# A change to a kernel

A Trainium2 kernel in Tile. Each change is traced through the code before it is run; then its result is given, and at the end why.

## The inputs

From the reference program:

~~~python
D_MODEL = 1024
BATCH = 1
SEQ = 256
DEPTH = 2
CHUNK = 64
Q_BLOCK = 128
P_DIM = 256
MLA_HEADS = 8
MLA_NOPE = 64
MLA_ROPE = 32
MLA_V = 64
Q_LORA = 256
KV_LORA = 256
ROPE_BASE = 10000.0
SB_HEADS = 8
SB_DIM = 64
FOX_HEADS = 16
FOX_DIM = 64
D_FF = ((-(-8 * D_MODEL // 3)) + 255) // 256 * 256
DEEPNORM_ALPHA = (2.0 * DEPTH) ** 0.25
DEEPNORM_BETA = (8.0 * DEPTH) ** -0.25
N_EVEN = (DEPTH + 1) // 2
N_ODD = DEPTH // 2
IN_A = Q_LORA + KV_LORA + MLA_ROPE
IN_B = 3 * SB_HEADS * SB_DIM
IN_C = 3 * FOX_HEADS * FOX_DIM + FOX_HEADS
MIX_A = MLA_HEADS * MLA_V + SB_HEADS * SB_DIM
MIX_C = FOX_HEADS * FOX_DIM
DEPTH_2 = 1
D_MIX = D_MODEL
RET_HEADS = 4
RET_DK = 128
RET_DV = 128
RET_CHUNK = 128
NSA_HEADS = 8
NSA_KV_GROUPS = 2
NSA_HPG = NSA_HEADS // NSA_KV_GROUPS
NSA_DH = 64
CMP_LEN = 32
CMP_STRIDE = 16
CMP_HID = 256
SEL_BLOCK = 64
SEL_TOPN = 16
WINDOW = 512
FORCED_SCORE = 1e9
ROPE_THETA = 10000.0
PEER_HEADS = 8
PEER_NKEYS = 128
PEER_TOPK = 16
PEER_DQ = 256
def setup_inputs(seed=0):
    out = dict(first_inputs(seed))
    for name, value in second_inputs(seed + 1).items():
        if name != "x":
            out[name + "_2"] = value
    return out
def setup_inputs(seed=0):
    import zlib
    import numpy as np
    out = dict(_drawn_inputs(seed))
    spreads = {}
    factors = {'a_q_norm': 8.0,
     'a_kv_norm': 8.0,
     'ple_b_gate': 8.0,
     'b_ada_2': 3.448,
     'g_norm_mix_2': 8.0,
     'pe_cmp_k_2': 8.0,
     'pe_cmp_v_2': 8.0,
     'w_cmp_k1_2': 3.569,
     'b_cmp_k1_2': 8.0,
     'w_cmp_k2_2': 3.546,
     'b_cmp_v1_2': 40.966,
     'g_norm_ffn_2': 7.647,
     'g_norm_final_2': 7.789}
    for name, (base, spread) in spreads.items():
        noise = np.random.default_rng([zlib.crc32(name.encode()), seed]).standard_normal(out[name].shape)
        drawn = base * np.exp(spread * noise) if base else spread * noise
        out[name] = __import__('jax').numpy.asarray(drawn.astype(out[name].dtype))
    for name, factor in factors.items():
        out[name] = (out[name] * factor).astype(out[name].dtype)
    return out
~~~

## The kernel

This version passes the check below. Parts that the changes do not touch are left out, as marked.

~~~python
import math
from contextlib import ExitStack
import numpy as np
import concourse.bass as bass
import concourse.tile as tile
from concourse import mybir
from concourse.ap import dram_disjoint_views
F32 = mybir.dt.float32
F32R = mybir.dt.float32r
BF = mybir.dt.bfloat16
U32 = mybir.dt.uint32
I32 = mybir.dt.int32
AF = mybir.ActivationFunctionType
ALU = mybir.AluOpType
AX = mybir.AxisListType
PSUM = bass.MemoryType.PSUM
DRAM = bass.MemoryType.DRAM
NEG = -1e30
# ... lines 19 to 25 stand in the diff
DFF = 2816
NF = DFF // 128
W2C = [4, 4, 4, 4, 4, 2]
A_GROUPS = [352, 352, 352]
C_GROUPS = [400, 384, 256]
M_GROUPS = [384, 408, 512, 512, 512, 512, 512]
VEC = {}
_n = 0
for _k, _w in (("ln1g0", 8), ("ln1b0", 8), ("ln2g0", 8), ("ln2b0", 8), ("ln1g1", 8), ("ln1b1", 8),
               ("ln2g1", 8), ("ln2b1", 8), ("qn", 2), ("kvn", 2), ("gmix", 8), ("gffn", 8),
               ("bada", 48), ("c", 8), ("pek", 16), ("pev", 16)):
    VEC[_k] = (_n, _w)
    _n += _w
NVEC = _n
ROWS = ["ln1g0", "ln1b0", "ln2g0", "ln2b0", "pleb0", "ln1g1", "ln1b1", "ln2g1", "ln2b1", "pleb1",
        "bga1", "bga2", "gfin", "misc"]
CON = {}
CON_W = {}
for _c, _items in (("conP", (("ident", 128), ("ones", 128), ("iota", 128))),
                   ("con0", (("chunk", 128), ("pastT", 128), ("past01", 128), ("negtri", 128), ("mlatab", 256),
                             ("mlac", 64), ("mlas", 64))),
                   ("con1", (("causal", 128), ("cumu", 256), ("foxab", 4))),
                   ("conM", (("causal2", 128), ("retc", 256), ("rets", 256), ("nsac", 128), ("nsas", 128),
                             ("dmat", 1024), ("cmask", 32), ("csel", 8), ("cblk", 512), ("fold", 32)))):
    _n = 0
    for _k, _w in _items:
        CON[_k] = (_c, _n, _w)
        _n += _w
    CON_W[_c] = _n
def constants():
    f = np.float32
    out = {c: np.zeros((128, n), f) for c, n in CON_W.items()}
    def put(k, a):
        c, o, w = CON[k]
        a = np.asarray(a, f)
        out[c][:a.shape[0], o:o + w] = a.reshape(a.shape[0], w)
    i = np.arange(128)
    put("ident", np.eye(128))
    put("ones", np.ones((128, 128)))
    for k in ("causal", "causal2"):
        put(k, np.where(i[None, :] <= i[:, None], 0.0, NEG))
    put("chunk", np.where(i[None, :] // 64 <= i[:, None] // 64, 0.0, NEG))
    past = i[:, None] < i[None, :]
    put("pastT", np.where(past, 0.0, NEG))
    put("past01", past)
    put("negtri", -(i[:, None] >= i[None, :]).astype(f))
    put("cumu", np.arange(128)[:, None] <= np.arange(256)[None, :])
    def rope(dim):
        inv = (1.0 / (f(10000.0) ** (np.arange(0, dim, 2, dtype=f) / f(dim)))).astype(f)
        ang = (np.arange(256, dtype=f)[:, None] * inv[None, :]).astype(f)
        return np.cos(ang), np.sin(ang)
    def tok(a):
        return a.reshape(2, 128, -1).transpose(1, 0, 2)
    c, s = rope(32)
    put("mlac", tok(np.concatenate([c, c], 1)))
    put("mlas", tok(np.concatenate([-s, s], 1)))
    put("mlatab", np.concatenate([np.ones((64, 256)), c.T, c.T, -s.T, s.T], 0))
    c, s = rope(128)
    put("retc", tok(np.concatenate([c, c], 1)))
    put("rets", tok(np.concatenate([-s, s], 1)))
    c, s = rope(64)
    put("nsac", tok(np.concatenate([c, c], 1)))
    put("nsas", tok(np.concatenate([-s, s], 1)))
    dm = np.zeros((128, 4, 256))
    d = np.arange(256)[None, :] - np.arange(128)[:, None]
    for h in range(4):
        lg = np.log1p(-(2.0 ** (-5.0 - h)))
        dm[:, h] = np.where(d >= 0, np.exp(np.where(d >= 0, d, 0) * lg), 0.0) * 128.0 ** -0.5
    put("dmat", dm)
    put("iota", np.broadcast_to(i, (128, 128)))
    ab = np.zeros((32, 4))
    ab[0::2] = [0.0, 1.0, -8.0, 0.0]
    ab[1::2] = [8.0, 0.0, 0.0, 1.0]
    put("foxab", ab)
    t = np.arange(256).reshape(2, 128).T
    n = np.arange(16)
    cm = np.where((16 * n + 31 <= t[:, :, None]) & (n < 15), 0.0, NEG)
    put("cmask", cm)
    put("fold", i[:, None] % 32 == np.arange(32)[None, :])
    put("csel", i[:, None] // 16 == np.arange(8)[None, :])
# ... lines 106 to 124 left out
def prep(z):
# ... lines 126 to 157 left out
    for l in range(2):
# ... lines 159 to 162 left out
        for h in range(2):
            k = 0
            for i, n in enumerate(W2C):
# ... lines 166 to 178 left out
    for i, a in enumerate([np.concatenate([kc, ks, kw], 1), np.concatenate([vc, vs, vw, gt.reshape(D, 24)], 1), nq, rq, rk, rv, rg]):
# ... lines 180 to 191 left out
    o["up"] = np.ascontiguousarray(z["peer_up_2"][0])
# ... lines 193 to 199 left out
        for nm in ("ln1", "ln2"):
# ... lines 201 to 213 left out
        for nm in ("ln1", "ln2"):
# ... lines 215 to 227 left out
def build(tc, nc, I, out, dbg=None):
    P = 128
    es = ExitStack()
    cp = es.enter_context(tc.tile_pool(name="cp", bufs=1))
    wp = es.enter_context(tc.tile_pool(name="wp", bufs=1))
    xp = es.enter_context(tc.tile_pool(name="xp", bufs=2))
# ... lines 234 to 237 left out
    def nm(s):
        cnt[0] += 1
        return f"{s}_{cnt[0]}"
    def acc():
        return ps.tile([P, 512], F32, tag="acc", name=nm("acc"))
    def mt():
        return ps.tile([P, 512], F32, tag="mt", name=nm("mt"))
# ... lines 245 to 259 left out
    ga = cp.tile([P, 2, D], F32, name="ga")
# ... lines 261 to 265 left out
    def load(src, n, part, lo_eng=None, before=None, behind=None):
# ... lines 267 to 274 left out
        for o in range(0, n, part):
            hi = wp.tile([P, 1024], F32R, tag="wh", name=nm("wh"), bufs=4)
            lo = wp.tile([P, 1024], F32R, tag="wl", name=nm("wl"), bufs=4)
            eng = dve if lo_eng is None else lo_eng[(o // part) % len(lo_eng)]
            i = act.copy(hi[:, :part], r[:, o:o + part])
            j = eng.tensor_sub(lo[:, :part], r[:, o:o + part], hi[:, :part].bitcast(F32))
# ... lines 281 to 290 left out
    class Ordered:
        def __init__(self, eng, on):
            self.eng, self.on, self.last = eng, on, None
        def __getattr__(self, name):
            f = getattr(self.eng, name)
            def issue(*args, **kw):
                inst = f(*args, **kw)
                if self.on:
                    after(inst, self.last)
                self.last = inst
# ... lines 301 to 312 left out
    def mm3(o, lh, ll, rh, rl, first, last):
        mm(o, lh, rh, start=first, stop=False)
        mm(o, lh, rl, start=False, stop=False)
        mm(o, ll, rh, start=False, stop=last)
# ... lines 317 to 320 left out
        if dbg is not None and key in dbg:
# ... lines 322 to 330 left out
    def csl(half):
        return slice(half * 512, (half + 1) * 512)
# ... lines 333 to 337 left out
    def token_major(T, srcs, widths_kc, n, cb, K=8, hook=None, tail=0, before=None, lo_eng=None, behind=None,
                    between=None):
        banks = [acc(), acc()]
        last = []
        k = 0
        for src, kc in zip(srcs, widths_kc):
            for h, l in load(src, kc * n, 2 * n, lo_eng, None if k else before, behind):
                for kk in range(2):
# ... lines 346 to 348 left out
                    if k >= K - tail:
                        last.append((k, h[:, s], l[:, s]))
# ... lines 351 to 354 left out
        for tt in range(2):
            if tt and between:
                between()
            for k, h, l in last:
# ... lines 359 to 375 left out
        after(act.activation(r, var, AF.Sqrt, bias=eps, scale=scale), prev)
        dve.reciprocal(r, r)
        return r
    def transposed(src, g=None, b=None, between=None):
        T = T_tiles(range(4))
        ms = [mt().rearrange("p (k t) -> p k t", k=2) for _ in range(4)]
        for tt in range(2):
# ... lines 383 to 387 left out
        if g is None:
            for j in range(4):
                T["last"] = put_hl(*T[j], ms[j])
            return T
        for j0 in (0, 2):
# ... lines 393 to 404 left out
            for j, t in zip((j0, j0 + 1), ts):
                if j:
                    T["last"] = put_hl(*T[j], t)
        return T
    def halves_T(src, g=None, b=None):
        T = T_tiles(range(4))
        ms = []
        def half(tt):
            if not ms:
                ms.extend(mt().rearrange("p (k t) -> p k t", k=2) for _ in range(4))
# ... lines 415 to 417 left out
            for j in range(4):
# ... lines 419 to 430 left out
                T["last", tt] = T["last"] = put_hl(h, l, t)
# ... lines 432 to 435 left out
    def layer_norm(r, grow, brow, between=None):
        parts = (slice(0, 384), slice(384, 768))
        rest = slice(768, D)
        for tt in range(2):
            st = sp.tile([P, 2, 6], F32, tag="st", name=nm("st"), bufs=2)
            mv = sp.tile([P, 3], F32, tag="mv", name=nm("mv"))
            for hh in range(2):
                dve.bn_stats(st[:, hh], r[:, tt, csl(hh)])
# ... lines 444 to 458 left out
        for half in range(2):
# ... lines 460 to 463 left out
    def new_x():
        return xp.tile([P, 2, D], F32, tag="x", name=nm("x"))
    def residual(x, r):
        def cb(tt, half, b):
            dve.scalar_tensor_tensor(r[:, tt, csl(half)], x[:, tt, csl(half)], ROOT2, b, op0=ALU.mult, op1=ALU.add)
        return cb
    def logits(q, k, mask, rows=128):
        banks = [mt(), mt()]
# ... lines 472 to 487 left out
    def transposeP(pt):
        outs = []
        for j in range(2):
            m = mt()
# ... lines 492 to 527 left out
    def act_set(i, prev=None):
        prev = prev or act.last
# ... lines 530 to 559 left out
    def ada_sum(g, a):
        br = row("bga1" if g == 2 else "bga2") if g in (2, 5) else None
        for hh in range(2):
            m = acc()
            if br is not None:
                mm(m, C("ones"), a[:, csl(hh)], start=True, stop=True)
                ada["adds"].append((ga[:, g // 3, csl(hh)], m, br[:, csl(hh)]))
# ... lines 567 to 573 left out
    def square_sum(x, tt, half):
        sq = sp.tile([P, 512], BF, tag="sqd", name=nm("sqd"), bufs=1)
        act.activation(sq, x[:, tt, csl(half)], AF.Square, accum_out=sqs[:, tt, half:half + 1])
    def rms_rows(x, xn, tt):
# ... lines 578 to 580 left out
        rooted = act.last
        i = dve.tensor_scalar(xn[:, tt, csl(0)], x[:, tt, csl(0)], rs, None, op0=ALU.mult)
        act.activation(xn[:, tt, csl(1)], x[:, tt, csl(1)], AF.Copy, scale=rs)
# ... lines 584 to 592 left out
    def ple_proj(half):
        (h, lo), (wh, wl) = ple["x"], ple["w"]
        for tt in range(2):
            b = acc()
            for k in range(2):
                mm3(b, h[:, k, tsl(tt)], lo[:, k, tsl(tt)], wh[:, csl(k)], wl[:, csl(k)], k == 0, k == 1)
            after(act.copy(ple["out"][:, tt, csl(half)], b), normed[0])
    def ffn_ple(x, l, ada_ids, gb):
        with tc.tile_pool(name=f"ff{l}", bufs=1) as fp:
# ... lines 602 to 605 left out
            ada["gate"] = T["last"]
# ... lines 607 to 619 left out
            r = new_x()
# ... lines 621 to 636 left out
            r2 = new_x()
            mark = ple["mark"] = {}
            def cbp(tt, half, b):
                t = fp.tile([P, 512], F32, tag="plet", name=nm("plet"), bufs=2)
                mark["b", tt] = dve.tensor_add(t, b, br[:, csl(half)])
# ... lines 642 to 644 left out
                dve.tensor_mul(t, t, pr[:, tt, csl(half)])
                mark["x", tt] = dve.tensor_add(r2[:, tt, csl(half)], t, r[:, tt, csl(half)])
# ... lines 647 to 652 left out
            halves(T, f"pg_{l}", cbp, between=lambda: half_T(1),
                   behind=[(None, normed[2])] * 2 + [(None, T["last", 0])] * 2)
# ... lines 655 to 662 left out
    x = new_x()
    identb = cp.tile([P, P], BF, name="identb")
    sc = cp.tile([P, 8], F32, name="sc")
    def load_x_T(j):
        s = csl(j)
# ... lines 668 to 676 left out
    with tc.tile_pool(name="a0", bufs=1) as hp:
# ... lines 678 to 689 left out
        with tc.tile_pool(name="a0p", bufs=1) as pp0:
# ... lines 691 to 717 left out
            def small_T(xn, g, tag):
                m = mt().rearrange("p (k t) -> p k t", k=2)
# ... lines 720 to 742 left out
            mkr = mt()
# ... lines 744 to 767 left out
        with tc.tile_pool(name="a0a", bufs=2) as ap:
# ... lines 769 to 783 left out
            def sb_z(m, j, a, last):
                q, k = QK[j][a * 64:(a + 1) * 64, 0], QK[j][a * 64:(a + 1) * 64, 1]
                mm(m[:, 0:256], k[:, 0:128], q, start=True, stop=last)
                mm(m[:, 256:384], k[:, 128:256], q[:, 128:256], start=last, stop=last)
            def sb_soft(j):
                SBS[j] = []
                ms = [mt(), mt()]
# ... lines 791 to 803 left out
            def sb_att(j):
                ATT[j] = []
                for a in range(2):
                    s = SBS[j][a]
                    m2 = mt()
# ... lines 809 to 835 left out
            r = new_x()
# ... lines 837 to 844 left out
    with tc.tile_pool(name="a1", bufs=1) as hp:
# ... lines 846 to 868 left out
        def rest_T():
            ada_sum(*ada["late"].pop(0))
            half_T(1)
            ada_adds(T["last"])
# ... lines 873 to 875 left out
        m = mt()[:32]
# ... lines 877 to 913 left out
        r = new_x()
# ... lines 915 to 926 left out
    def make(eng, first=None):
# ... lines 928 to 935 left out
        after(eng.tensor_sub(lo, r, hi.bitcast(F32)), first)
# ... lines 937 to 940 left out
    with tc.tile_pool(name="a2", bufs=1) as hp:
# ... lines 942 to 949 left out
        def rope_tm(b, nh, d, cc, s_):
            A = hp.tile([P, 512], F32, tag="ropeA", name=nm("rA"), bufs=2)[:, :nh * d].rearrange("p (h d) -> p h d", h=nh)
# ... lines 952 to 954 left out
            dve.tensor_mul(A, bv, cc[:, None, :].to_broadcast([P, nh, d]))
            dve.tensor_mul(Bt[:, :, :hd], bv[:, :, hd:], s_[:, None, :hd].to_broadcast([P, nh, hd]))
            dve.tensor_mul(Bt[:, :, hd:], bv[:, :, :hd], s_[:, None, hd:].to_broadcast([P, nh, hd]))
            return A, Bt
# ... lines 959 to 966 left out
        def cbm0(tt, b):
            A, Bt = rope_tm(b, 6, 64, ctab("nsac", tt), ctab("nsas", tt))
            for d in range(2):
                pool_.tensor_add(kvc[:, 0, tt, :, d], A[:, 0:2], Bt[:, 0:2])
            pool_.tensor_add(ksw[:, tt].rearrange("p a (g d) -> p (a g) d", g=2), A[:, 2:6], Bt[:, 2:6])
# ... lines 972 to 976 left out
        def cbm2(tt, b):
            A, Bt = rope_tm(b, 8, 64, ctab("nsac", tt), ctab("nsas", tt))
            pool_.tensor_add(nqr[:, tt].rearrange("p (h d) -> p h d", h=8), A, Bt)
        def cbm3(tt, b):
            act.activation(sg[:, tt], b, AF.Silu)
        def cbrope(dst):
            def f(tt, b):
                A, Bt = rope_tm(b, 4, 128, ctab("retc", tt), ctab("rets", tt))
                pool_.tensor_add(dst[:, tt].rearrange("p (h d) -> p h d", h=4), A, Bt)
# ... lines 986 to 988 left out
        def tr4(dst, srcs):
            m = mt()
            for i, s in enumerate(srcs):
# ... lines 992 to 1000 left out
        def blocks(n):
            c2 = hp.tile([P, 2, 256], F32, tag="c2", name=nm("c2"))
            m = mt().rearrange("p (g t) -> p g t", g=2)
# ... lines 1004 to 1023 left out
        def hidden_sum(n):
            four = hp.tile([P, 256], F32, tag="hid4", name=nm("hid4"))
            act.copy(four, HID[n])
            b = mt()[:32, :256]
# ... lines 1028 to 1033 left out
        def compressed_T(n):
            hid = HID[n]
            hidT = hp.tile([P, 2, 128], F32, tag="hidT", name=nm("hidT"))
            m = mt()
# ... lines 1038 to 1043 left out
        def compressed(n):
# ... lines 1045 to 1047 left out
            m = mt()
# ... lines 1049 to 1063 left out
        def cmp_logits(tt):
            m = mt()[:, :128]
# ... lines 1066 to 1083 left out
        def cmp_T():
            m = mt()
# ... lines 1086 to 1104 left out
        py = []
# ... lines 1106 to 1111 left out
        def ret_scores(h_):
            m = mt()
# ... lines 1114 to 1141 left out
        def ret_out(y):
            oT.update(T_tiles((2, 3)))
            for j2 in range(2):
                m = mt()
# ... lines 1146 to 1173 left out
            return f
        def first():
            compressed(1)
            PT = transposeP(PS.pop(0))
            cmp_logits(0)
            cmp_logits(1)
            nsa_logits(1)
            nsa_pv(0, PT)
        group8(T, "m_g3", 512, cbrope(rqk[0]), hook={1: lambda: (compressed(0), compressed_T(1)), 2: first, 6: step(1, cmp_T)})
        group8(T, "m_g4", 512, cbrope(rqk[1]), hook={2: step(2), 4: lambda: ret_T(0), 6: step(3)})
        group8(T, "m_g5", 512, cbv, hook={2: step(4), 4: lambda: ret_T(1), 6: step(5)})
        def scores(*hs):
            return lambda: [ret_scores(h) for h in hs]
        group8(T, "m_g6", 512, cbm3, hook={2: scores(0, 1), 4: step(6), 6: scores(2, 3)})
        py += [acc(), acc()]
        for h_ in range(4):
            ret_pv(h_)
        y = ret_norm()
        step(7)()
        xm = new_x()
        act_set(3)
        def cbo(tt, half, b):
            t = hp.tile([P, 512], F32, tag="ropeA", name=nm("mo"), bufs=2)
            mark["b", tt] = dve.tensor_mul(t, b, ga[:, 0, csl(half)])
            mark["x", tt] = dve.tensor_add(xm[:, tt, csl(half)], t, x[:, tt, csl(half)])
            square_sum(xm, tt, half)
            if half:
                mark["n", tt], _ = rms_rows(xm, x, tt)
        halves(oT, "m_out", cbo, hook={4: lambda: ret_out(y)})
    dump("x4", xm)
    for first in (mark["x", 0], mark["n", 0]):
        make(dve, first)
    T = transposed(x, am[:, 1], modT[:, 2], between=lambda: ada_sum(5, last_ada[0]))
    ada_adds(T["last"])
    x = xm
    pp = es.enter_context(tc.tile_pool(name="pp", bufs=1))
    NE, NA = 64, 24
    cnt_b = []
    store = {}
    nxt = [0]
    spare = []
    def block(n=512):
        return pp.tile([P, 516], F32, tag="A", name=nm("A"), bufs=NA)[:, :n]
    def quarters(A):
        return A.rearrange("p (q w) -> p q w", q=4)[:, :, 0:128]
    def keep(e, home=None):
        if NA0 <= e < NB0:
            store[e] = home if home is not None else block(516)
            return quarters(store[e])
        store[e] = home[:, 0:512] if home is not None else spare.pop(0) if spare else block()
        return store[e].rearrange("p (q w) -> p q w", q=4)
    def feed(eng, lag):
        while order and freed and freed[0] <= now[0] - lag:
            freed.pop(0)
            make(eng)
    def down_steps():
        A, b = keep(TURN[nxt[0]]), acc()
        nxt[0] += 1
        for a in range(2):
            h, l = made.pop(0)
            for k in range(8):
                xh, xl = T[k // 2]
                mm3(b[:, a * 256:(a + 1) * 256], h[:, tsl(k)], l[:, tsl(k)], xh[:, k % 2], xl[:, k % 2], k == 0, k == 7)
                if k == 7:
                    freed.append(now[0])
                    if a:
                        act.activation(A, b.rearrange("p (q w) -> p q w", q=4), AF.Gelu_apprx_tanh)
                yield
    run = [None, 0]
    def fill(n, eng, lag):
        now[0] += 1
        feed(eng, lag)
        for _ in range(n):
            if run[1] == 0:
                if nxt[0] == NST:
                    return
                run[:] = [down_steps(), 16]
            next(run[0])
            run[1] -= 1
    def more_down(w=None):
# ... lines 1254 to 1260 stand in the diff
    with tc.tile_pool(name="rp", bufs=1) as rp:
        sk = [block() for _ in range(4)]
        for i, s in enumerate(sk):
            nc.sync.dma_start(s, I["sk"][:, csl(i)])
        idx = rp.tile([P, 2, 16, 8, 4], BF, name="idxf")
        vals = block().rearrange("p (a h s k) -> p a h s k", a=2, h=8, s=2)
        tv = rp.tile([P, 8, 16], F32, name="tv")
        tj = rp.tile([P, 8, 16], U32, name="tj")
        iu = block().bitcast(U32).rearrange("p (a h s k) -> p a h s k", a=2, h=8, s=2)
        slotw = rp.tile([P, P], F32, name="slotw")
        slotb = rp.tile([P, 2, P, 4], BF, name="slotb")
        slotp = rp.tile([P, P, 3, 4], BF, name="slotp")
        iota1 = rp.tile([P, P], BF, name="iota1")
        iota4 = rp.tile([P, 16, 4], BF, name="iota4")
        oh2 = xp.tile([P, 2, 16, 128], BF, tag="x", name="oh2")
        cand = xp.tile([P, 8, 112], F32, tag="row", name="cand", bufs=2)
        L2 = xp.tile([P, 2, 8, P], BF, tag="row", name="L2", bufs=2)
        def top16(rows):
            for v, vout, iout in rows:
                dve.max(vout[:, 0:8], v)
            for v, vout, iout in rows:
                dve.max_index(iout[:, 0:8], vout[:, 0:8], v)
            for v, vout, iout in rows:
                dve.match_replace(v, vout[:, 0:8], v, -3e38)
            for v, vout, iout in rows:
                dve.max(vout[:, 8:16], v)
            for v, vout, iout in rows:
                dve.max_index(iout[:, 8:16], vout[:, 8:16], v)
        def query(c, w):
            q = block()
            act.copy(q, feat_pair(T, w=w, by_k=c == 0))
            return q.rearrange("p (a t) -> p a t", a=2)
        def scores(c, q):
            m = mt()
            for tt in range(2):
                for p_ in range(2):
                    mm(m[:, tsl(tt * 2 + p_)], q[:, p_, tsl(tt)], sk[c // 2][:, tsl(2 * (c % 2) + p_)], start=True, stop=True)
            S = block()
            act.copy(S, m)
            return S.rearrange("p (a b n) -> p a b n", a=2, b=2)
        def key_rows(c, S):
            return [(S[:, tt, p_], vals[:, tt, c, p_], iu[:, tt, c, p_]) for tt in range(2) for p_ in range(2)]
        def pair_rows(tt, c, n=1):
            v, o = vals[:, tt, c:c + n], cand[:, c:c + n]
            dve.tensor_add(o[:, :, 0:64].rearrange("p h (a b) -> p h a b", a=4),
                           v[:, :, 0, 0:4, None].to_broadcast([P, n, 4, 16]),
                           v[:, :, 1, None, :].to_broadcast([P, n, 4, 16]))
            dve.tensor_add(o[:, :, 64:112].rearrange("p h (a b) -> p h a b", a=12),
                           v[:, :, 0, 4:16, None].to_broadcast([P, n, 12, 4]),
                           v[:, :, 1, None, 0:4].to_broadcast([P, n, 12, 4]))
            return [(cand[:, i], tv[:, i], tj[:, i]) for i in range(c, c + n)]
        def slots(tt):
            for p_ in range(2):
                act.copy(idx[:, p_], iu[:, tt, :, p_].rearrange("p h r -> p r h")[:, :, :, None].to_broadcast([P, 16, 8, 4]))
            ev = block()[:, 0:384].rearrange("p (a h k) -> p a h k", a=3, h=8)
            w = ev[:, 2]
            fill(8, dve, 1)
            dve.tensor_sub(w, tv, tv[:, :, 0:1].to_broadcast([P, 8, 16]))
            act.activation(w, w, AF.Exp)
            ab_ = block().bitcast(U32).rearrange("p (a n) -> p a n", a=4)
            abf = rp.tile([P, 5, 128], BF, tag="abf", name=nm("abf"))
            j = tj.rearrange("p h k -> p (h k)")
            for i, (n, op) in enumerate(((4, ALU.logical_shift_right), (2, ALU.logical_shift_right),
                                         (15, ALU.bitwise_and), (3, ALU.bitwise_and))):
                dve.tensor_scalar(ab_[:, i], j, n, None, op0=op)
            dve.tensor_copy(abf[:, 0:4], ab_)
            far = abf[:, 4]
            dve.tensor_scalar(far, abf[:, 0], 4.0, None, op0=ALU.is_ge)
            dve.tensor_scalar(abf[:, 1], abf[:, 1], -12.0, None, op0=ALU.add)
            dve.tensor_sub(abf[:, 1::2], abf[:, 1::2], abf[:, 0:4:2])
            dve.tensor_mul(abf[:, 1::2], abf[:, 1::2], far[:, None, :].to_broadcast([P, 2, 128]))
            dve.tensor_add(abf[:, 0:4:2], abf[:, 0:4:2], abf[:, 1::2])
            fill(6, dve, 1)
            ohs = []
            for p_ in range(2):
                oh = oh2[:, p_]
                dve.tensor_tensor(oh.rearrange("p r (a b) -> p r a b", b=4),
                                  abf[:, 2 * p_].rearrange("p (a b) -> p a b", b=4)[:, None].to_broadcast([P, 16, 32, 4]),
                                  iota4[:, :, None, :].to_broadcast([P, 16, 32, 4]), op=ALU.is_equal)
                oh4 = oh.rearrange("p r (h k d) -> p (r h) k d", h=8, d=4)
# ... lines 1341 to 1351 left out
            for p_, oh in enumerate(ohs):
                dve.tensor_add(ev[:, p_].rearrange("p h k -> p (h k)"), oh[:, 0], oh[:, 1])
            return ev
        def slots_T(tt, ev):
            m = mt()
# ... lines 1357 to 1366 left out
        def gen_chunk(ch):
            stg = rp.tile([P, P, 16], F32, tag="stg", name=nm("stg"), bufs=2)
            for q8 in range(2):
# ... lines 1370 to 1376 left out
                for q4 in range(2):
# ... lines 1378 to 1382 left out
                    m = mt()
                    for i in range(4):
# ... lines 1385 to 1387 left out
                        mm(cnt_b[0][:, ch // 8 * NJ:(ch // 8 + 1) * NJ], R[:, 4 * q4 + i], L[:, 4 * q4 + i, 2 * NA0:2 * NB0],
# ... lines 1389 to 1393 left out
        for _ in range(2):
            make(dve, T["last"])
# ... lines 1396 to 1412 left out
        for tt in range(2):
# ... lines 1414 to 1434 left out
    dve.on = False
    mp_ = es.enter_context(tc.tile_pool(name="mp", bufs=2))
    W = 257
    Pd = nc.dram_tensor("Pd", (NJ * P, W), F32, kind="Internal").ap()
    Pv = dram_disjoint_views(Pd, NJ)
    wk = xp.tile([P, 1024], F32, tag="row", name="wk", bufs=2)
    Mf, uf = wk[:, 0:2 * NJ].bitcast(BF), wk[:, 784:784 + NJ].bitcast(BF)
    M = Mf.rearrange("p (c j) -> p c j", c=4)
    totf = wk[:NJ, 224:480].bitcast(BF)
    totb = totf.rearrange("p (c t) -> p c t", c=4)
    pr = wk[:, 224:224 + 4 * NJ]
    posi = wk[:, 672:672 + NJ].bitcast(U32)
    u2 = uf.rearrange("p (b j) -> p b j", b=2)
    few = wk[:, 784:792]
# ... lines 1449 to 1451 left out
    pool_.iota(pid[:, 0:1].bitcast(I32), pattern=[[0, 1]], base=0, channel_multiplier=1)
    act.copy(oneb, C("ones"))
    dve.tensor_copy(pid[:, 1:2], pid[:, 0:1].bitcast(I32))
    dve.tensor_scalar(tri, C("iota"), pid[:, 1:2], None, op0=ALU.is_gt)
    dve.tensor_scalar(uf, cnt_b[0][:, 0:2 * NJ], 0.5, None, op0=ALU.is_gt)
    dve.tensor_mul(M[:, 1], u2[:, 0], u2[:, 1])
    dve.tensor_sub(M[:, 0:3:2], u2, M[:, 1, None, :].to_broadcast([P, 2, NJ]))
    dve.tensor_sub(M[:, 3], oneb[:, :NJ], u2[:, 0])
    dve.tensor_sub(M[:, 3], M[:, 3], M[:, 2])
    b = mt()
    for c in range(4):
        mm(b[:NJ, tsl(c)], M[:, c], oneb, start=c == 0, stop=c == 3)
    act.copy(totf, b[:NJ])
# ... lines 1465 to 1468 left out
    def load_gates():
        if groups:
            g = groups.pop(0)
            gates[g] = mp_.tile([P, 2048], F32, tag="sg", name=nm("G"), bufs=3).rearrange("p (c e t) -> p c e t", c=16, e=8)
            nc.sync.dma_start(gates[g], Gd[:, :, 8 * g:8 * g + 8, :].rearrange("c p e t -> p c e t"))
    def weigh(e):
        G, A = gates[e // 4], store[e]
        free = not NA0 <= e < NB0
        for a in range(2):
            i = 2 * e + a
            g = G[:, :, i % 8].rearrange("p (b c) t -> p b c t", b=2)
            o = A.rearrange("p (q w) -> p q w", q=4)[:, 2 * a:2 * a + 2, 0:128].rearrange("p b (c t) -> p b c t", c=8)
            dve.tensor_mul(o, o, g)
            if not free:
                pool_.iota(A[:, 258 * a + 128:258 * a + 129].bitcast(I32), pattern=[[0, 1]], base=i * P,
                           channel_multiplier=1)
        if free:
            return
        for a in range(2):
            j = 2 * (e - NA0) + a
            nc.gpsimd.indirect_dma_start(Pv[j], bass.IndirectOffsetOnAxis(ap=posi[:, j:j + 1], axis=0),
                                         A[:, 258 * a:258 * a + W], None)
        store.pop(e)
    def hl_pair():
        return (mp_.tile([P, 2, 256], F32R, tag="ph", name=nm("ph")),
                mp_.tile([P, 2, 256], F32R, tag="pl", name=nm("pl")))
    def parts(r, used=(0, 1)):
        ws = {}
        for a in used:
            h = wp.tile([P, 1024], F32R, tag="wh", name=nm("wh"), bufs=4)
            l = wp.tile([P, 1024], F32R, tag="wl", name=nm("wl"), bufs=4)
            put_hl(h, l, r[:, a * 1024:(a + 1) * 1024])
            ws[a] = (h, l)
        return ws
    def up(banks, ph, pl, u, a, tt, half, first, last):
        mm3(banks[tt][half], ph[:, a, tsl(tt)], pl[:, a, tsl(tt)], u[a][0][:, csl(half)], u[a][1][:, csl(half)],
            first, last)
    def static_parts(e):
        ph, pl = hl_pair()
        put_hl(ph, pl, store.pop(e).rearrange("p (a t) -> p a t", a=2))
        r = wp.tile([P, 2048], F32, tag="wr", name=nm("wr"), bufs=4)
        nc.sync.dma_start(r.rearrange("p (a d) -> p a d", a=2),
                          I["up"][2 * e * P:(2 * e + 2) * P].rearrange("(a p) d -> p a d", a=2))
        return ph, pl, parts(r)
    def static_up(e, ph, pl, u, first=False):
        for a in range(2):
            for tt in range(2):
                for half in range(2):
                    up(upb, ph, pl, u, a, tt, half, first and a == 0, False)
    def row_parts(i, used):
        tts = set(used[0]) | set(used[1])
        tiles = [a for a in range(2) if used[a]]
        o, n = (0, W) if len(tts) == 2 else (128 * min(tts), 129)
        Pc = block(516).rearrange("p (a w) -> p a w", a=2)
        a0, a1 = tiles[0], tiles[-1] + 1
        nc.sync.dma_start(Pc[:, a0:a1, o:o + n],
                          Pd[(2 * i + a0) * P:(2 * i + a1) * P, o:o + n].rearrange("(a p) w -> p a w", p=P))
        if i % 7 < 3:
            r = mp_.tile([P, 2048], F32, tag="sg", name=nm("wr"), bufs=3)
        else:
            r = wp.tile([P, 2048], F32, tag="wr", name=nm("wr"), bufs=4)
        for a in tiles:
            nc.gpsimd.indirect_dma_start(r[:, a * 1024:(a + 1) * 1024], None, I["up"],
                                         bass.IndirectOffsetOnAxis(ap=Pc[:, a, 128:129].bitcast(U32), axis=0))
        ph, pl = hl_pair()
        b0, b1 = min(tts), max(tts) + 1
        v = Pc.rearrange("p a (b w) -> p a b w", b=2)[:, a0:a1, b0:b1, 0:128]
        put_hl(*(x.rearrange("p a (b t) -> p a b t", b=2)[:, a0:a1, b0:b1] for x in (ph, pl)), v)
        return ph, pl, parts(r, tiles)
    def row_up(i, used):
        ph, pl, u = row_parts(i, used)
        for a in range(2):
            for tt in used[a]:
                for half in range(2):
                    up(upb, ph, pl, u, a, tt, half, False, False)
    w29 = load(I["dn"][TURN[nxt[0]]], 2048, 1024)
    b = mt()
    mm(b[:, :4 * NJ], tri, Mf, start=True, stop=False)
    for c in range(4):
        o = b[:, c * NJ:(c + 1) * NJ]
        mm(o, totb[:, c], tri[:NJ, :NJ], start=False, stop=False)
        for c_ in range(c):
            mm(o, totb[:, c_], oneb[:NJ, :NJ], start=False, stop=False)
        mm(b[:, 4 * NJ + c:4 * NJ + c + 1], totb[:, c], oneb[:NJ, 0:1], start=False, stop=c == 3)
    dve.tensor_mul(pr, Mf, b[:, :4 * NJ])
    dve.tensor_add(pr[:, 0:2 * NJ], pr[:, 0:2 * NJ], pr[:, 2 * NJ:4 * NJ])
    dve.tensor_add(posi, pr[:, 0:NJ], pr[:, NJ:2 * NJ])
# ... lines 1556 to 1566 stand in the diff
    def blocks_of(j):
        return [tt for tt, t in ((0, j < T0), (1, T1 <= j < T2)) if t]
    early = {6: 4, 12: 5, 19: 0}
    dve.on = True
    last, total, steps = 0, len(work), NB0 - nxt[0] + 1
    for k in range(NE - nxt[0]):
        more_down(None if k else w29)
        while work and work[0] < max(nxt[0] - 1, NST) and total - len(work) < (k + 1) * total // steps:
            weigh(work.pop(0))
            if len(work) % 4 == 2:
                load_gates()
        if k in early:
            e = early[k]
            static_up(e, *static_parts(e), first=k == min(early))
    while work:
        weigh(work.pop(0))
    dve.on = False
    for e in (1, 2, 3):
        static_up(e, *static_parts(e))
    order_ = [(i, (blocks_of(2 * i), blocks_of(2 * i + 1))) for i in range(NJ // 2)]
    two = [x for x in order_ if len(x[1][0]) + len(x[1][1]) == 4]
    one = [x for x in order_ if 0 < len(x[1][0]) + len(x[1][1]) < 4]
    one = [x for xs in zip(one[:len(one) // 2], one[len(one) // 2:]) for x in xs] + one[2 * (len(one) // 2):]
    seq = []
    while two or one:
        if two:
            seq.append(two.pop(0))
        if one:
            seq.append(one.pop(0))
    rest = list(range(NB0, NE - 1))
    gap = len(seq) // (len(rest) + 1)
    for n, q in enumerate(seq):
        row_up(*q)
        if rest and n % gap == gap - 1:
# ... lines 1601 to 1629 stand in the diff
        for half in range(2):
            for a in range(2):
                up(upb, ph, pl, u, a, tt, half, False, a == 1)
            s = csl(half)
            dve.tensor_mul(xf[:, tt, s], upb[tt][half], ga[:, 1, s])
            dve.tensor_add(xf[:, tt, s], xf[:, tt, s], x[:, tt, s])
            square_sum(xf, tt, half)
        ss = sp.tile([P, 1], F32, tag="ss", name=nm("ss"))
        dve.tensor_add(ss, sqs[:, tt, 0:1], sqs[:, tt, 1:2])
        rs = rstd_of(ss, eps6, 1.0 / D, [P, 1])
        for half in range(2):
            s = csl(half)
            dve.tensor_mul(xg[:, tt, s], xf[:, tt, s], gfin[:, s])
            if half:
                act.activation(xg[:, tt, s], xg[:, tt, s], AF.Copy, scale=rs)
            else:
                dve.tensor_scalar(xg[:, tt, s], xg[:, tt, s], rs, None, op0=ALU.mult)
            (nc.scalar if half else nc.sync).dma_start(out[tt, :, s], xg[:, tt, s])
    es.close()
def kernel(**inputs):
    import concourse.bacc as _bacc
    from concourse.bass_utils import run_bass_kernel_spmd as _run
    arrays = prep(inputs)
    nc = _bacc.Bacc("TRN2", target_bir_lowering=False, num_devices=1)
    ins = {k: nc.dram_tensor(k, v.shape, mybir.dt.from_np(v.dtype), kind="ExternalInput").ap() for k, v in arrays.items()}
    out = nc.dram_tensor("out_dram", (2, 128, D), F32, kind="ExternalOutput").ap()
    with tile.TileContext(nc) as tc:
        build(tc, nc, ins, out)
    r = _run(nc, [arrays], core_ids=[0])
    return r.results[0]["out_dram"].reshape(1, 256, D)
~~~

## The check

Each version is built for the chip and then run in the instruction-level simulator with its race detector on. The run must end, and the outputs must be finite and agree with the reference within bounds. A version can fail by a data race, a semaphore race, a deadlock, NaN or inf, wrong values, a read of memory that it has not written, or a refusal by the build. The simulator fills memory that was never written with NaN and refuses most reads of bytes that still belong to an earlier tile. Tile gives a tile its slot at its first write; tiles of one tag take their slots in the order in which the code first writes them, while other ready work may be reordered; a deadlock over slots is found when the kernel is built. The race detector takes semaphore waits and drains, with what follows from them, as order. Queue order serves between TensorE's matmuls and transposes, except in the row-tile case below; on another engine it does not order a compute instruction's write after an earlier compute instruction's read, whatever the distance. It also counts as data races, when nothing orders them, two engines on one PSUM bank and 32-partition quadrant, reads included; two matmuls from different row tiles of one tiling mode into one bank and quadrant; and two Pool instructions in which different Q7 cores both read or both write the same 16 partitions, the cores being counted from each operand's start partition. A wait on an engine's compute instruction covers its earlier compute instructions. Most reads of SBUF or PSUM bytes last written under another tensor's name are refused, padding included.

## Change 1, to the kernel above

~~~diff
--- before.py
+++ after.py
@@ -19,7 +19,8 @@
 TAIL = 8
 NST, NA0, NB0 = 28, 6, 62
 NJ = 2 * (NB0 - NA0)
-T0, T1, T2 = 71, 24, 96
+T0, T1, T2 = 69, 24, 94
+T0M, T2M = 72, 97
 TURN = list(range(NA0, NST)) + list(range(NA0)) + list(range(NST, 64))
 ROOT2 = 4.0 ** 0.25
 D = 1024
@@ -1254,7 +1255,7 @@
         e = TURN[nxt[0]]
         nxt[0] += 1
         w = w or load(I["dn"][e], 2048, 1024)
-        A = keep(e, mp_.tile([P, 516], F32, tag="B", name=nm("B"), bufs=2) if e >= 30 and e % 8 >= 6 else None)
+        A = keep(e, mp_.tile([P, 516], F32, tag="B", name=nm("B"), bufs=2) if e in (30, 31, 62, 63) else None)
         act.activation(A, feat_pair(T, bank=mt, w=w).rearrange("p (q w) -> p q w", q=4), AF.Gelu_apprx_tanh)
     Gd = dr.tile([16, P, P, 16], F32, name="Gd")
     dve.on = True
@@ -1556,11 +1557,13 @@
     dve.tensor_copy(few[:, 0:4], b[:, 4 * NJ:4 * NJ + 4])
     dve.tensor_add(few[:, 1:2], few[:, 1:2], few[:, 0:1])
     dve.tensor_add(few[:, 2:3], few[:, 2:3], few[:, 1:2])
-    for i, (n, op) in enumerate(((T1, ALU.is_lt), (T0, ALU.is_gt), (T2, ALU.is_gt))):
-        dve.tensor_scalar(few[:, i:i + 1], few[:, i:i + 1], 128.0 * n, None, op0=op)
+    for o, i, n, op in ((3, 1, T0, ALU.is_gt), (4, 2, T2, ALU.is_gt), (0, 0, T1, ALU.is_lt), (1, 1, T0M, ALU.is_gt),
+                        (2, 2, T2M, ALU.is_gt)):
+        dve.tensor_scalar(few[:, o:o + 1], few[:, i:i + 1], 128.0 * n, None, op0=op)
+    flags = few[:, 5:7].bitcast(I32)
+    dve.tensor_add(flags[:, 0:1], few[:, 3:4], few[:, 4:5])
     dve.tensor_add(few[:, 0:1], few[:, 0:1], few[:, 1:2])
-    flag = few[:, 4:5].bitcast(I32)
-    dve.tensor_add(flag, few[:, 0:1], few[:, 2:3])
+    dve.tensor_add(flags[:, 1:2], few[:, 0:1], few[:, 2:3])
     for _ in range(2):
         load_gates()
     upb = [[acc(), acc()], [acc(), acc()]]
@@ -1601,29 +1604,36 @@
             static_up(rest[0], *static_parts(rest.pop(0)))
     e = NE - 1
     ph, pl, u = static_parts(e)
-    v = nc.values_load(flag[0:1, 0:1])
     engines = (pe, dve, act, pool_)
-    for eng in engines:
-        eng.last = None
-    with tc.If(v > 0, preferred_fallthrough_block=False):
-        more = [[mt(), mt()], [mt(), mt()]]
-        out_of = [(i, [[tt for tt in range(2) if tt not in blocks_of(2 * i + a)] for a in range(2)]) for i in range(NJ // 2)]
+    def left_out(flag, covered, asked):
+        need = lambda j: [tt for tt in asked(j) if tt not in covered(j)]
+        out_of = [(i, [need(2 * i), need(2 * i + 1)]) for i in range(NJ // 2)]
         out_of = [(i, used) for i, used in out_of if used[0] or used[1]]
         todo = [[(i, a) for i, used in out_of for a in range(2) if tt in used[a]] for tt in range(2)]
-        for i, used in out_of:
-            ph_, pl_, u_ = row_parts(i, used)
-            for a in range(2):
-                for tt in used[a]:
-                    for half in range(2):
-                        up(more, ph_, pl_, u_, a, tt, half, (i, a) == todo[tt][0], (i, a) == todo[tt][-1])
-        for tt in range(2):
-            for half in range(2):
-                t = block()
-                dve.tensor_mul(t, more[tt][half], ga[:, 1, csl(half)])
-                dve.tensor_add(x[:, tt, csl(half)], x[:, tt, csl(half)], t)
-    for eng in engines:
-        eng.last = None
+        v = nc.values_load(flag)
+        for eng in engines:
+            eng.last = None
+        with tc.If(v > 0, preferred_fallthrough_block=False):
+            more = [[mt(), mt()], [mt(), mt()]]
+            for i, used in out_of:
+                ph_, pl_, u_ = row_parts(i, used)
+                for a in range(2):
+                    for tt in used[a]:
+                        for half in range(2):
+                            up(more, ph_, pl_, u_, a, tt, half, (i, a) == todo[tt][0], (i, a) == todo[tt][-1])
+            for tt in range(2):
+                for half in range(2):
+                    t = block()
+                    dve.tensor_mul(t, more[tt][half], ga[:, 1, csl(half)])
+                    dve.tensor_add(x[:, tt, csl(half)], x[:, tt, csl(half)], t)
+        for eng in engines:
+            eng.last = None
+    def wider(j):
+        return [tt for tt, t in ((0, j < T0M), (1, T1 <= j < T2M)) if t]
+    left_out(flags[0:1, 0:1], blocks_of, wider)
+    left_out(flags[0:1, 1:2], wider, lambda j: [0, 1])
     gfin = row("gfin")
+    dve.on = True
     act_set(3)
     xf, xg = new_x(), new_x()
     for tt in range(2):
~~~

### Trace

1. The diff in order.
 - Hunk 1: T0 71→69 and T2 96→94; new T0M=72, T2M=97.
 - Hunk 2: tag "B" (2 slots) now serves only e in (30, 31, 62, 63). Tiles 38, 39, 46, 47, 54, 55 move to tag "A" (24 slots).
 - Hunk 3: the flag arithmetic in `few` (wk columns 784:792) gives two int32 flags, `few[:, 5:7]`.
 - Hunk 4: the single If becomes `left_out(...)`, called twice, each with its own `values_load`, four `mt()` banks, and A tiles. After that `dve.on = True` is set before the last loop, which uses `xf, xg` of tag "x".

2. Flag arithmetic. After the two cumulative adds, few0 = rows only for tt 0, few1 = that plus rows for both, few2 = that plus rows only for tt 1. The loop writes column 3 = few1 > 128·69, column 4 = few2 > 128·94, then overwrites 0, 1, 2 in place with the T1, T0M and T2M tests. Is column 1 or 2 overwritten before its second use? Columns 3 and 4 are formed first. Column 3 held the "none" count, which no later printed line reads. `flags[:, 0:1]` = col3+col4 and `flags[:, 1:2]` = col0+col1+col2, each written before its load. Columns 5 and 6 lie within the eight of `few`, and the adds write int32 as the former `flag` did. This closes.

3. Coverage. Blocks 69 and 70 of tt 0 and 94 and 95 of tt 1 leave the main sum; 71 and 96 were already outside it. `few1 > 128*72` implies `few1 > 128*69`, so whenever the second flag is raised by T0M or T2M the first is raised too. If only T1 raises it, the middle blocks hold nothing for their half. The sum is complete in every case.

4. Main sequence. i=12..33 have four uses (22 entries). i=0..11 and i=34..46 have fewer (25 entries), with i=34 using ([0,1],[1]). len(seq)=47, rest=[62], gap=47//2=23, so e=62 goes out at n=22. i=47 drops out. The first matmul of `upb` is still at k=6 with `first=True`, and the stop is still in the last loop. No bank changes owner.

5. First `left_out`. need(69)=[0], need(70)=need(71)=[0], need(94)=need(95)=need(96)=[1]. out_of is i=34, 35, 47, 48; todo[0]=[(34,1),(35,0),(35,1)], todo[1]=[(47,0),(47,1),(48,0)]. Both lists are nonempty, so all four `more` banks are started, stopped and read. For i=34, tiles=[1], o=0, n=129: Pc columns 0..128 of a=1 are loaded, the index is column 128, and the view reads 0..127. For i=47, o=128, n=129: columns 128..256 are loaded, and 128 and 129..256 are read. Every byte read was loaded.

6. Second `left_out`. tt 0 asks for j>=72, tt 1 for j<24 and j>=97; both are nonempty. Its four `mt()` tiles come after the reads of the first four. `flags` lives in wk, tag "row"; `gfin = row("gfin")` comes after both loads, so wk is not replaced before the second read. In code order the static ph, pl, u of e=63 are written before both Ifs and last read after them, as with the single one. This closes too.

7. Tag "A" pressure. The name w29 suggests nxt=29 at the loop, although the number of earlier steps depends on omitted lines. With 56 tiles of work and steps=34, tiles alive before weighing at step k are 24+k minus floor(56k/34): 24 at k=0; at k=9 (e=38, the first moved one) 33-14=19; at k=33 even fewer. The order of `work` is omitted, but the count does not depend on it unless the gate stalls. At k=9 there are five slots of margin. B's later users 62 and 63 need 30 and 31 weighed, which are weigh tiles rather than statics. No cycle is seen here.

8. The line `dve.on = True` in hunk 4. With `on` set, `issue` does `after(inst, self.last)`, so each VectorE instruction is held behind the previous one in code order. Before, the last loop ran with `dve.on = False`. Does any tile of the last loop need VectorE work to move ahead of its code order?

9. Slots of tag "x". The pool is `xp`, `bufs=2`, and `new_x()` passes no other number. Live tiles at that point:
 - `x` (the former `xm`), still read by `dve.tensor_add(xf[:, tt, s], xf[:, tt, s], x[:, tt, s])` for tt=0 and for tt=1.
 - `xf`, first written by `dve.tensor_mul(xf[:, 0, s], upb[0][0], ...)`.
 - `xg`, first written by `dve.tensor_mul(xg[:, 0, s], xf[:, 0, s], gfin[:, s])`, at the end of tt=0.
 Earlier users of the tag, such as `oh2` and the x before the mixer, are finished. So three tiles want two slots: x in one, xf in the other.

10. Run by hand. tt=0: xf[:,0] is written for half 0 and half 1, both reading x[:,0]; then the sum, the root and the reciprocal; then xg[:,0,0:512] is to be written. xg needs a slot. xf is read later, so only x's slot can serve. x is released after all its accessors, among them the tt=1 adds, half 0 and half 1. Without ordering, those VectorE adds depend only on `upb[1]`, `ga` and x, and may be issued ahead of the xg multiply, so the kernel closes. With ordering, the tt=1 multiply and add stand behind `tensor_mul(xg[:, 0, ...])` through the chain of `after`. The xg multiply waits for x's release; the release waits for the tt=1 adds; the adds wait for the xg multiply. A cycle.

11. Can something break it? `self.last` was set to None by `left_out`, but that cuts only the chain before the loop; `act_set(3)` does not switch `dve.on` off as far as the printed call shows. The helper `rstd_of` issues `dve.reciprocal`, which is also chained. The loop's printed lines never set `dve.on` back. The x reads in the Ifs are earlier. All the links of the cycle are in printed lines, apart from the line that makes `dve` an `Ordered` and the body of `after`, whose use elsewhere shows that it places an instruction behind another.

12. Weighing. The flags, split coverage, Pc ranges and A-slot count close. The ordering switched on around a loop that has three live "x" tiles in two slots does not depend on timing or data, and slots are resolved when the kernel is built, before any value is compared. The forecast is a deadlock over tag "x" found in the build.

Verdict before the run: it deadlocks (chance of passing: 6 in 100).

### Result

The version deadlocked.

~~~text
DeadlockException: Deadlock detected!
Tile x_2960_19141 (needed by I-19167, InstTensorTensor from kernel.py::298) is waiting for a slot of tag 'x' of pool 'xp' (bufs=2); all of that tag's slots are held by x_1435_8588, x_2959_19140.
If the tiles on a line above must be live at the same time, raise bufs= for their tag or give some of them another tag.
  line 1666, in kernel: with tile.TileContext(nc) as tc:
~~~

## Trying a fix

Step 10 found it: x_2960_19141 is `xg`, x_1435_8588 the old `x`, x_2959_19140 `xf`, in the two slots of `x`. The last `dve.on = True` closes the cycle; the repair tried here lets the tt=1 reads of `x` pass the first `xg` write, as before.

~~~diff
--- before.py
+++ after.py
@@ -1634,5 +1634,4 @@
     left_out(flags[0:1, 1:2], wider, lambda j: [0, 1])
     gfin = row("gfin")
-    dve.on = True
     act_set(3)
     xf, xg = new_x(), new_x()
~~~

With `dve.on` False, the tt=1 multiplies and adds may run before `xg` is first written, so `x` frees its slot, as in the passing kernel. The message shows `xf` already placed, so the slots of the steps before it seem to close. The two flags, both conditional blocks and the moved A tiles remain; their values and races have not been run yet. The hand checks of steps 2 to 6 hold, so a pass is likely. Chance of passing: 88 in 100.

The patched version passed the check.

The pass confirms that, without `dve.on = True` before the last loop, the build finds its slots and the outputs agree; it was not run on a chip. The patch cures the fault for the check by taking back that one line, and gives up the code order of VectorE work in that loop. The flags, both conditional blocks and the moved tiles stay. The patched run tested those hunks together, so it bears them out only as far as the check and its input reach.

## Why change 1 failed

The rule that decides the case is that a tile's slot comes free only after all its accessors, so none of them may be ordered behind the first write of the tile that waits for the slot. It comes from `bufs=2`, `issue` and the message. Before the change the same three tiles shared the two slots, but `dve.on` was False, so the last reads of `x` could be issued first.

On a chip. The build stops while the instructions are being ordered, so no program exists and nothing reaches a chip.

The trace in hindsight. The forecast of step 12 was right, and steps 8 to 10 decided it. Step 11 infers the body of `after` from its use; the deadlock agrees with that inference, and so does the pass of the patched version, where only the line that switched the chain on is gone.

Step 7 rests on left-out lines: its starting figure of 24 live tiles and nxt=29 are guesses. It also takes 56 tiles of work, which covers only those from `NA0` to `NB0`. `weigh` has a `free` branch for the eight static tiles, `static_parts` applies no gates, and the printed loops show no other caller of `weigh`, so the static tiles are likely in `work` too. Weighing one of them pops nothing from `store`, so `24+k minus floor(56k/34)` does not give the live tiles, and the margin of five slots is not established.

Step 3 says that the middle blocks hold nothing for their half if only the `T1` test raises the second flag. That is so only while the first flag is down: with `few1` above 128·69 and not above 128·72, the blocks 69 to 71 do hold rows for tt 0. The first flag is then raised and its conditional block adds them, so the step's conclusion that the sum is complete still holds.

Recounts hold: 22 and 25 entries make 47, the gap is 23, and `out_of` is i=34, 35, 47, 48. The pass of the patched version settles that tag "A" finds its slots, and that the outputs agree for the tested input; it does not show which flags that input raised.

To carry over. When a change switches on code-order chaining for an engine, count the live tiles of each tag in the code that follows against `bufs`. Where they exceed it, check whether a slot's release depends on an instruction of that engine that now stands behind the one needing the slot.
